# A change to a kernel

A Trainium2 kernel in Tile. Each change is traced through the code before it is run; then its result is given, and at the end why.

## The inputs

From the reference program:

~~~python
D_MODEL = 1024
BATCH = 1
SEQ = 1024
DEPTH = 1
CHUNK = 64
HEAD_DIM = 64
N_HEADS_A = 8
N_HEADS_B = 8
WIDTH_A = N_HEADS_A * HEAD_DIM
WIDTH_B = N_HEADS_B * HEAD_DIM
LEFT_CHUNKS = 8
BAND = (LEFT_CHUNKS + 1) * CHUNK
REL_CLIP = 256
N_REL = 2 * REL_CLIP + 1
SB_BLOCK = 128
D_FF = -(-8 * D_MODEL // (3 * 256)) * 256
IN_COLS = 3 * WIDTH_A + 3 * WIDTH_B + 2 * D_MODEL
DEEPNORM_ALPHA = (2 * DEPTH) ** 0.25
DEEPNORM_BETA = (8 * DEPTH) ** -0.25
LN_EPS = 1e-5
kernel_name = "hybrid_chunk_relbias_stickbreaking_deepnorm"
_drawn_inputs = setup_inputs
def setup_inputs(seed: int = 0) -> dict:
    key = jax.random.key(seed)
    ks = jax.random.split(key, 16)
    D = D_MODEL
    x = jax.random.normal(ks[0], (BATCH, SEQ, D), jnp.float32)
    w_in = jax.random.normal(ks[1], (DEPTH, D, IN_COLS), jnp.float32) * D ** -0.5
    col_scale = jnp.concatenate([
        jnp.ones((2 * WIDTH_A,)), jnp.full((WIDTH_A,), DEEPNORM_BETA),
        jnp.ones((2 * WIDTH_B,)), jnp.full((WIDTH_B,), DEEPNORM_BETA),
        jnp.ones((2 * D,))]).astype(jnp.float32)
    w_in = w_in * col_scale
    b_gate = 0.01 * jax.random.normal(ks[2], (DEPTH, 2 * D), jnp.float32)
    rel_bias = 0.1 * jax.random.normal(ks[3], (DEPTH, N_HEADS_A, N_REL), jnp.float32)
    w_proj_a = jax.random.normal(ks[4], (DEPTH, WIDTH_A, D), jnp.float32) * WIDTH_A ** -0.5
    w_proj_b = jax.random.normal(ks[5], (DEPTH, WIDTH_B, D), jnp.float32) * WIDTH_B ** -0.5
    w_out = jax.random.normal(ks[6], (DEPTH, D, D), jnp.float32) * (D ** -0.5 * DEEPNORM_BETA)
    ln1_g = 1.0 + 0.02 * jax.random.normal(ks[7], (DEPTH, D), jnp.float32)
    ln1_b = 0.02 * jax.random.normal(ks[8], (DEPTH, D), jnp.float32)
    w_ffn_in = jax.random.normal(ks[9], (DEPTH, D, 2 * D_FF), jnp.float32) * D ** -0.5
    w_ffn_out = jax.random.normal(ks[10], (DEPTH, D_FF, D), jnp.float32) * (D_FF ** -0.5 * DEEPNORM_BETA)
    ln2_g = 1.0 + 0.02 * jax.random.normal(ks[11], (DEPTH, D), jnp.float32)
    ln2_b = 0.02 * jax.random.normal(ks[12], (DEPTH, D), jnp.float32)
    return {"x": x, "w_in": w_in, "b_gate": b_gate, "rel_bias": rel_bias,
            "w_proj_a": w_proj_a, "w_proj_b": w_proj_b, "w_out": w_out,
            "ln1_g": ln1_g, "ln1_b": ln1_b, "w_ffn_in": w_ffn_in,
            "w_ffn_out": w_ffn_out, "ln2_g": ln2_g, "ln2_b": ln2_b}
def setup_inputs(seed=0):
    import zlib
    import numpy as np
    out = dict(_drawn_inputs(seed))
    spreads = {}
    factors = {'b_gate': 64.0,
     'rel_bias': 8.0,
     'w_proj_a': 3.309,
     'ln1_g': 2.749,
     'ln1_b': 2.86,
     'ln2_g': 7.991,
     'ln2_b': 8.159}
    for name, (base, spread) in spreads.items():
        noise = np.random.default_rng([zlib.crc32(name.encode()), seed]).standard_normal(out[name].shape)
        drawn = base * np.exp(spread * noise) if base else spread * noise
        out[name] = __import__('jax').numpy.asarray(drawn.astype(out[name].dtype))
    for name, factor in factors.items():
        out[name] = (out[name] * factor).astype(out[name].dtype)
    return out
~~~

## The kernel

This version passes the check below. Parts that the changes do not touch are left out, as marked.

~~~python
from contextlib import ExitStack
import numpy as np
import concourse.bacc as _bacc
import concourse.bass as bass
import concourse.tile as tile
from concourse import bass_utils, mybir
from concourse.masks import make_identity
from concourse._compat import with_exitstack
F32 = mybir.dt.float32
F32R = mybir.dt.float32r
AF = mybir.ActivationFunctionType
ALU = mybir.AluOpType
PSUM = bass.MemoryType.PSUM
DRAM = bass.MemoryType.DRAM
P = 128
S = 1024
D = 1024
KT = D // P
DH = 64
N_PAIR = 4
N_REL = 513
D_FF = 2816
NF = D_FF // P
ALPHA = 2.0 ** 0.25
EPS = 1e-5
BIG = 1e30
HW = 512
LO, HI = slice(0, HW), slice(HW, 2 * HW)
LAG = 2
LEAD = ((6, 8, 9, 9, 10, 10, 11, 11, 12, 12, 13, 13), (7, 8, 9, 9, 10, 10, 11, 11, 12, 12, 13, 14))
FILL = (18, 18, 18, 18, 18, 18, 18, 34, 38, 38, 38, 38, 39, 37, 38, 38)
AHEAD = 8
SLOTS = dict(bw=9, pt=4, yt=3, qs=2, kh=2, kl=2, v=2, gt=3, kp=4, op=8, xt=16)
BANKS = dict(mm=2, sc=2, tr=3, pv=1)
@with_exitstack
def hybrid_trunk_kernel(ctx: ExitStack, tc, x, xt, w_first, w_v, w_in, b_gate, rel_bias, w_proj,
                        w_out, ln1_g, ln1_b, ln1_gb, w_ffn_in, w_ffn_out, ln2_g, ln2_b, out):
    nc = tc.nc
    cst = ctx.enter_context(tc.tile_pool(name="cst", bufs=1))
    sml = ctx.enter_context(tc.tile_pool(name="sml", bufs=4))
    ps = ctx.enter_context(tc.tile_pool(name="ps", bufs=1, space=PSUM))
    dr = ctx.enter_context(tc.tile_pool(name="dr", bufs=1, space=DRAM))
    pool = ctx.enter_context(tc.tile_pool(name="slots", bufs=1))
    def slot(tag, name, dtype=F32):
        return pool.tile([P, 1024], dtype, tag=tag, name=name, bufs=SLOTS[tag])
    turn_of = {}
    def cycle(tags, name, dtype=F32):
        turn_of[tags] = turn_of.get(tags, -1) + 1
        return slot(tags[turn_of[tags] % len(tags)], name, dtype)
    QKV = ("qs", "kh", "kl", "v")
    def bank(tag, name):
        return ps.tile([P, HW], F32, tag=tag, name=name, bufs=BANKS[tag])
    def dram(name, n):
        return [dr.tile([P, 1024], F32, name=f"{name}{i}") for i in range(n)]
    mm = nc.tensor.matmul
    tr = nc.tensor.transpose
    dma = nc.sync.dma_start
    ident = cst.tile([P, P], F32, name="ident")
    make_identity(nc, ident)
    neghalf = cst.tile([P, 1], F32, name="neghalf")
    nc.gpsimd.memset(neghalf, -0.5)
    bg = cst.tile([P, 16], F32, name="bg")
    q_dr = [dr.tile([2 * P, S], F32, name=f"q_dr{i}") for i in range(8)]
    k_dr = [dr.tile([2 * P, S], F32, name=f"k_dr{i}") for i in range(8)]
    v_dr = [dr.tile([P, 8192], F32, name=f"v_dr{i}") for i in range(2)]
    y_dr = dram("y_dr", 8)
    g_dr = dram("g_dr", 16)
    m_dr = dram("m_dr", 8)
    n1_dr = dram("n1_dr", 8)
    GROUPS = ((0, 5), (5, 11))
    ORDER = (1, 2, 5, 3, 6, 7, 4)
    s_dr = [{p: dr.tile([P, (q1 - q0) * 1024], F32, name=f"s_dr{g}_{p}") for p in ORDER}
            for g, (q0, q1) in enumerate(GROUPS)]
    rel_dr = dr.tile([8, 896], F32, name="rel_dr")
    def split(dst_h, dst_l, src):
        return (nc.scalar.copy(dst_h, src),
                nc.vector.tensor_tensor(dst_l, src, dst_h.bitcast(F32), ALU.subtract))
    def mm3(acc, pairs):
        n = len(pairs)
        i = 0
        for lh, ll, rh, rl in pairs:
            mm(acc, lh, rh, start=(i == 0), stop=False)
            mm(acc, lh, rl, start=False, stop=False)
            i += 1
            mm(acc, ll, rh, start=False, stop=(i == n))
    def prep_left(W, nm, src, tag="op", raw="gt"):
        L = W["L"] = slot(raw, f"wL{nm}")
        dma(L, src)
        W["hl"] = split_w(L, f"wl{nm}", tag)
    def split_w(raw, nm, tag):
        h = slot(tag, f"{nm}h", F32R)
        l = slot(tag, f"{nm}l", F32R)
        split(h, l, raw)
        return h, l
    def prep_right(W, nm, src, tag, tag_a=None, swap=False):
        W["R"] = slot("gt", f"wR{nm}")
        dma(W["R"], src)
        right_sums_b(W, nm, tag)
        right_sums_a(W, nm, tag_a or tag, swap)
    def right_sums_b(W, nm, tag):
        sub = ALU.subtract
        L, R = W["L"], W["R"]
        ta = slot("kp", f"ta{nm}")
        tb = slot("kp", f"tb{nm}")
        nc.vector.tensor_tensor(ta[:, LO], R[:, LO], L[:, LO], sub)
        nc.vector.tensor_tensor(tb[:, LO], R[:, HI], ta[:, LO], sub)
        nc.vector.tensor_tensor(tb[:, HI], L[:, HI], tb[:, LO], sub)
        W["hb"] = split_w(tb, f"wb{nm}", tag)
        W["ta"] = ta
    def right_sums_a(W, nm, tag, swap=False):
        R, ta = W["R"], W["ta"]
        a, b = (LO, HI) if swap else (HI, LO)
        nc.vector.tensor_tensor(ta[:, HI], R[:, a], R[:, b], ALU.subtract)
        W["ha"] = split_w(ta, f"wa{nm}", tag)
    def prep_last(W, nm, tag):
        c = slot(tag, f"wc{nm}", F32R)
        split(c[:, LO], c[:, HI], W["R"][:, HI])
        W["c"] = c
    def product(acc, W, ops, p, first):
# ... lines 120 to 127 left out
        for kt in range(4):
            ks = slice(kt * P, (kt + 1) * P)
            rh, rl = ops[p][kt]
            for i, (lw, rx) in enumerate(((wh, rh), (wh, rl), (wl, rh))):
                mm(acc, lw[:, ks], rx, start=(first and kt == i == 0),
                   stop=(kt == 3 and i == 2), skip_group_check=not first)
    added = []
    def pair_steps(nm, W, ops, c, done, xtag="mm"):
        st = {}
        def begin(key, tag, p):
            st[key] = bank(tag, f"{key}{nm}")
            product(st[key], W, ops, p, True)
        def add(dst, src):
            added[:] = [nc.vector.tensor_tensor(dst, src, dst, ALU.add)]
        def p1():
            begin("sx", xtag, 1)
            nc.scalar.copy(c("11"), st["sx"])
        def p2():
            begin("sy", "sc", 2)
            add(c("11"), st["sy"])
            done("11", None)
        def p6():
            product(st["sx"], W, ops, 6, False)
            nc.scalar.copy(c("12"), st["sx"])
        def p5():
            begin("sz", "sc", 5)
            nc.scalar.copy(c("22"), st["sz"])
        def p7():
            product(st["sx"], W, ops, 7, False)
            add(c("22"), st["sx"])
            done("22", None)
        def p3():
            product(st["sz"], W, ops, 3, False)
            add(c("12"), st["sz"])
            done("12", None)
        def p4():
            product(st["sx"], W, ops, 4, False)
            done("21", st["sx"])
        return [p1, p2, p6, p5, p7, p3, p4]
    work = []
    for br in range(2):
        for i in range(4):
            work.append(("qk", br * 4 + i, br * 12 + i, br * 12 + 4 + i))
    V_AT = 5
    work.insert(V_AT, ("v",))
    N_GATE, N_SQUASHED = 5, 4
    work += [("g", j, 24 + j, 32 + j) for j in range(N_GATE)]
    Wa = [dict() for _ in work]
    def left(i):
        prep_left(Wa[i], f"p{i}", w_in[work[i][2]])
    def right(i):
        prep_right(Wa[i], f"p{i}", w_in[work[i][3]], "op")
        prep_last(Wa[i], f"p{i}", "kp")
# ... lines 181 to 183 left out
        for nm in ("s24", "s13"):
# ... lines 185 to 189 left out
    def x_part(k, cs):
        return xraw[k][:, cs]
    warm = cst.tile([P, 256], F32, name="warm")
    nc.vector.memset(warm, 0.0)
    warm_ps = bank("mm", "warm")
    for _ in range(4):
        mm(warm_ps[:, 0:256], warm[:, 0:P], warm, start=True, stop=True)
    xh, xl = [], []
    for k in range(KT):
# ... lines 199 to 202 left out
    def x_in(ks, cs):
        for k in ks:
            dma(xraw[k][:, cs], xt[int(cs == HI), k])
    def split_x(k, cs):
        return split(xh[k][:, cs], xl[k][:, cs], x_part(k, cs))
    def in_order(instructions):
        for ins in instructions:
            tc.keep_in_program_order(ins)
# ... lines 211 to 222 left out
    def s_sums(kt):
        a_lo, a_hi, b_lo, b_hi = (x_part(k, cs) for k in (kt, kt + 4) for cs in (LO, HI))
        s24 = slot("kp", f"s24_{kt}")
        put = nc.vector.tensor_tensor
        put(b_hi, a_hi, b_hi, ALU.add)
        put(s24[:, LO], b_hi, a_lo, ALU.subtract)
        put(s24[:, HI], b_lo, s24[:, LO], ALU.subtract)
        put(b_lo, a_lo, a_hi, ALU.subtract)
        split(*sops["s24", kt], s24)
    def s13_split(kt, cs, src):
        split(*(t[:, cs] for t in sops["s13", kt]), x_part(kt + 4, src))
    def s_op(nm, half):
        return [tuple(t[:, half] for t in sops[nm, kt]) for kt in range(4)]
# ... lines 236 to 239 left out
    def small_inputs():
        rel_sb = cycle(QKV, "rel_sb")[0:8, 0:896]
        rel_in = cycle(QKV, "rel_in")[0:8, 0:N_REL]
        nc.gpsimd.dma_start(rel_in, rel_bias)
        nc.gpsimd.tensor_copy(rel_sb[:, 383:896], rel_in[:, ::-1])
        nc.gpsimd.tensor_copy(rel_sb[:, 0:383], rel_in[:, 512:513].to_broadcast([8, 383]))
        nc.gpsimd.dma_start(rel_dr, rel_sb)
        dma(bg, b_gate)
    def store_hl(d, hi, lo):
        parts = d.rearrange("(p n) c -> n p c", n=2)
        for n, t in enumerate((hi.bitcast(F32), lo)):
            dma(parts[n], t)
    def project_plain(i):
        pair = work[i][1]
        accs = {(side, half.start): bank("pv" if side and half == HI else "tr",
                                         f"plain{side}_{half.start}")
                for half in (LO, HI) for side in range(2)}
        def part(side, half, k, first, last):
            o = (k // 2 % 2) * HW + side * 2 * P + (k % 2) * P
            wh, wl = (t[:, o:o + P] for t in w0hl[k // 4])
            for n, (lw, rx) in enumerate(((wh, xh), (wh, xl), (wl, xh))):
                mm(accs[side, half.start], lw, rx[k][:, half], start=(first and n == 0),
                   stop=(last and n == 2))
        for k in range(KT):
# ... lines 264 to 268 left out
        def take():
            for side, (scale, d) in enumerate(((-0.125, q_dr), (1.0, k_dr))):
                h = cycle(("qs", "kl"), f"hi{side}_{i}", F32R)
                t = cycle(("qs", "kl"), f"lo{side}_{i}")
                for half in (LO, HI):
                    acc = accs[side, half.start]
                    nc.scalar.activation(h[:, half], acc, AF.Copy, scale=scale)
                    nc.vector.scalar_tensor_tensor(t[:, half], acc, scale,
                                                   h[:, half].bitcast(F32),
                                                   ALU.mult, ALU.subtract)
                store_hl(d[pair], h, t)
        return take
    def project(i):
        kind, pair = work[i][:2]
        tl = {}
        def tile_of(side):
            if side not in tl:
                tl[side] = cycle(("qs", "kl") if i < 3 and side == "1" else QKV, f"c{side}_{i}")
            return tl[side]
        def c(name):
            return tile_of(name[1])[:, (LO, HI)[int(name[0]) - 1]]
        def out_qk(side):
            scale = (-0.125 if pair < 4 else 0.125) if side == "1" else 1.0
            t = tl[side]
            h = cycle(QKV, f"hi{side}_{i}", F32R)
            nc.scalar.activation(h, t, AF.Copy, scale=scale)
            nc.vector.scalar_tensor_tensor(t, t, scale, h.bitcast(F32), ALU.mult, ALU.subtract)
            d = (q_dr, k_dr)[side == "2"]
            store_hl(d[pair], h, t)
        def out_g(side):
            col = (int(side) - 1) * 8 + pair
            if pair < N_SQUASHED:
                nc.scalar.activation(tl[side], tl[side], AF.Sigmoid, bias=bg[:, col:col + 1])
            dma(g_dr[2 * pair + int(side) - 1], tl[side])
        out = dict(qk=out_qk, g=out_g)[kind]
        def done(name, acc):
            if name == "21":
                nc.scalar.copy(c("21"), acc)
                out("1")
            elif name == "12":
                out("2")
        return pair_steps(f"p{i}", Wa[i], ops_x, c, done, "pv" if i == 3 else "mm")
    v_src = [[None] * 2 for _ in range(3)]
    v_ops = {}
    def v_load():
        for n, (blk, tags) in enumerate(((0, ("gt", "gt")), (3, ("gt", "kp")), (2, ("kp", "kp")))):
            for h, tag in enumerate(tags):
                v_src[n][h] = slot(tag, f"wv{blk}_{h}")
        again = [slot("kp", "wv1_60"), cycle(QKV, "wv1_61")]
        for n, blk in ((0, 0), (2, 2), (1, 3)):
            for h in range(2):
                dma(v_src[n][h], w_v[blk, h])
        for h in range(2):
            dma(again[h], w_v[1, h])
        v_src.append(again)
    def v_prepare(p):
        put, sub = nc.vector.tensor_tensor, ALU.subtract
        v_ops[p] = []
        for h in range(2):
            X, U, Z, Y = (v_src[n][h] for n in range(4))
            hi, lo = (slot("op", f"v{s}{p}_{h}", F32R) for s in "hl")
            src = {1: X, 2: Z, 5: X, 3: U, 4: Z}.get(p)
            if src is None:
                src = Y if p == 6 else slot("gt", f"wv1_{p}{h}")
# ... lines 333 to 341 left out
    def v_steps():
        bx, by, tiles = [None] * 4, [None] * 4, {}
        def spread(ap):
            return ap.rearrange("p (n c) -> p n c", n=8)
        def tile_of(name, j):
            if (name, j) not in tiles:
                tiles[name, j] = cycle(QKV, f"vc{name}_{j}")
            o = spread(tiles[name, j])
            return o[:, :, 0:DH].bitcast(F32R), o[:, :, DH:P]
        def done(name, j, src):
            hi, lo = tile_of(name, j)
            split(hi, lo, src)
            br, t = int(name in ("12", "22")), j + 4 * int(name[0] == "2")
            dma(v_dr[br][:, t * 1024:(t + 1) * 1024], tiles[name, j])
        def step(p, following):
            accs = by if p in (2, 5, 3) else bx
            first = p in (1, 2, 5)
            def run():
                if following:
                    v_prepare(following)
                if first:
                    for j in range(4):
                        tag = ("mm", "mm", "sc", "sc")[j] if accs is by else ("tr", "tr", "tr", "pv")[j]
                        accs[j] = bank(tag, f"v{p}_{j}")
                for h in range(2):
                    for j in range(4):
                        for i in range(2):
# ... lines 369 to 371 left out
                            for n, (a, b) in enumerate(((xh_, wh), (xh_, wl), (xl_, wh))):
                                mm(accs[j], a, b, start=(first and kt == n == 0),
                                   stop=(kt == 3 and n == 2), skip_group_check=True)
                for j in range(4):
# ... lines 376 to 389 left out
    def aside_work(i):
        if i == 3:
            small_inputs()
        if i in (3, 6):
            sum_wo(i // 6)
        if i >= len(work) - 9:
            store_proj(i - len(work) + 9)
    def run_pairs(steps, left, right, also=lambda i: None, first=2, aside=lambda i: None,
                        then=lambda: None, wide=None, then_right=None, early=lambda: None):
        n = len(steps)
        for j in range(first):
            for p in steps[j][:2]:
# ... lines 402 to 404 left out
        for i in range(n):
            rest = steps[i][2:] if i < first else steps[i]
            for j, p in enumerate(rest):
# ... lines 408 to 419 left out
                if j == 1 and i + 2 < n and wide not in (i + 1, i + 2):
                    left(i + 2)
                aside(i)
            also(i)
    def begin_w(srcs, name, raw, hl, lo_eng, in_turn=False):
# ... lines 425 to 433 left out
            def part(cs):
                for ins in (nc.scalar.copy(hi[:, cs], r[:, cs]),
                            lo_eng.tensor_tensor(lo[:, cs], r[:, cs], hi[:, cs].bitcast(F32),
                                                 ALU.subtract)):
                    if tied:
                        tc.keep_in_program_order(ins)
# ... lines 440 to 446 left out
    def load_w(*args):
        return begin_w(*args)()
    wt_dr = {n: dram(f"wt_dr{n}_", 2) for n in ("t1", "t2", "t3", "t4")}
    wo_src = {n: [w_out[b, j] for j in range(2)] for b, n in enumerate(("11", "12", "21", "22"))}
    def sum_wo(j):
        put, sub = nc.vector.tensor_tensor, ALU.subtract
        x_, y_, z_, u_ = (cycle(QKV, f"wo{n}r{j}") for n in ("11", "12", "21", "22"))
        for t, n in ((x_, "11"), (y_, "12"), (u_, "22"), (z_, "21")):
            dma(t, wo_src[n][j])
        put(x_, y_, x_, sub)
        put(y_, y_, u_, sub)
        put(u_, u_, x_, sub)
        put(z_, z_, u_, sub)
        for t, n in ((x_, "t1"), (y_, "t3"), (u_, "t2"), (z_, "t4")):
            dma(wt_dr[n][j], t)
    wp_dr = [dram(f"wp_dr{i}_", 2) for i in range(8)]
    def store_proj(i):
        br, cc = divmod(i, 4)
        take = lambda name, dtype=F32: cycle(QKV, name, dtype)
        srcs = [(cs, w_proj[2 * cc + j][:, br * HW:(br + 1) * HW])
                for j, cs in enumerate((LO, HI))]
        for d, t in zip(wp_dr[i], load_w(srcs, f"proj{i}", take, take, nc.vector)):
            dma(d, t.bitcast(F32))
    def of(tag):
        return lambda name, dtype=F32: slot(tag, name, dtype)
    def begin_gate(i, lo_eng):
        return begin_w(w_in[24 + (i % 2) * 8 + i // 2], f"g{i}", of("op"), of("op"), lo_eng)
    def gate(i, w, half_way, freed=None):
        gt = slot("gt", f"gate{i}")
        acc = [bank("mm", f"gps{i}_{hf}") for hf in range(1 if freed is None else 2)]
        def part(hf, k):
            ks = slice(k * P, (k + 1) * P)
            for j, (lw, rx) in enumerate(((w[0], xh), (w[0], xl), (w[1], xh))):
                mm(acc[hf], lw[:, ks], rx[k][:, (LO, HI)[hf]], start=(k == j == 0),
                   stop=(k == KT - 1 and j == 2))
                yield 1.0
        def take(hf):
            nc.scalar.copy(gt[:, (LO, HI)[hf]], acc[hf])
        if freed is None:
            for hf in range(2):
                if hf:
                    acc.append(bank("mm", f"gps{i}_1"))
                    half_way()
                for k in range(KT):
# ... lines 491 to 508 left out
    def left_again(i):
        Wa[i]["L"] = slot("gt", f"wLp{i}")
        dma(Wa[i]["L"], w_in[work[i][2]])
# ... lines 512 to 518 left out
    s_sums(2)
    prep_left(Wa[3], "p3", w_in[work[3][2]], raw="kp")
    right_sums_b(Wa[1], "p1", "op")
    s_sums(3)
    def rest_of_start():
        right_sums_a(Wa[1], "p1", "op")
        for kt in range(4):
            s13_split(kt, LO, HI)
        for kt in range(4):
            s13_split(kt, HI, LO)
        prep_last(Wa[1], "p1", "kp")
    def right_or_v(i):
        if i + 1 == V_AT:
            v_load()
            v_prepare(1)
        else:
            right(i + 1)
    run_pairs([v_steps() if i == V_AT else project(i) for i in range(1, len(work))],
              lambda i: left(i + 1) if i > 2 else left_again(3) if i == 2 else None,
              right_or_v, first=3, then=rest_of_start, also=aside_work, wide=V_AT - 1, then_right=2)
    first_gate = 2 * N_GATE
    first_w = begin_gate(first_gate, nc.vector)()
    def load_qk(hd):
        i, h = hd["i"], hd["h"]
        n = 2 * i + h
        rows = slice(h * P, (h + 1) * P)
        for key in ("qs", "kh", "kl"):
            t = hd[key] = slot(key, f"{key}{n}", F32R)
            if key == "qs":
                dma(t.bitcast(F32), q_dr[i][rows])
            else:
                src = k_dr[i][rows].rearrange("(p n) c -> p n c", n=2)
                j = ("kh", "kl").index(key)
                dma(t.bitcast(F32), src[:, j:j + 1].broadcast_to([DH, 2, S]))
        if hd["br"] == 0:
            hd["end_bias"] = rel_bias_tile(hd)
    def load_v(hd):
        n = 2 * hd["i"] + hd["h"]
        t = slot("v", f"v{n}", F32R)
        hd["v"] = t.rearrange("p (t c) -> p t c", t=8)
        src = v_dr[n // 8].rearrange("p (t n c) -> p n t c", t=8, n=8)
        dma(hd["v"].bitcast(F32), src[:, n % 8])
    def scores(name, hd, b, c0, n):
        q = hd["qs"][:, b * P:(b + 1) * P]
        ksl = slice(b * P + c0, b * P + c0 + n)
        sc = bank("sc", name)
        mm(sc[:, 0:n], q, hd["kh"][:, ksl], start=True, stop=False)
        if n == P:
            fill_until(state["t"] + 0.5)
        mm(sc[:, 0:n], q, hd["kl"][:, ksl], start=False, stop=True)
        return sc
    def weight_tiles(nm, g):
        if g == 0:
            return [slot("bw", f"w_{nm}_{i}") for i in range(4)]
        t = [slot("bw", f"w_{nm}_{i}") for i in range(2)]
        return [t[0][:, 0:512], t[0][:, 512:896], t[1][:, 0:256], t[1][:, 256:384]]
    def rel_bias_tile(hd):
        head = hd["n"]
        braw = slot("kp", f"braw{head}")
        src = rel_dr[head:head + 1, 0:640]
        dma(braw[:, 0:640],
            bass.AP(tensor=src.tensor, offset=src.offset, ap=[[1, P], [1, 640]]))
        def end(tied=True):
            bias = hd["bias"] = slot("kp", f"bias{head}")
            ins = nc.scalar.activation(bias[:, 0:640], braw[:, 0:640][:, ::-1], AF.Copy, scale=-1.0)
            if tied:
                tc.keep_in_program_order(ins)
            eng = nc.vector if tied else nc.gpsimd
            eng.memset(bias[0:DH, 576:640], BIG)
            eng.memset(bias[DH:P, 0:DH], BIG)
        return end
    undivided = []
    def flush_soft():
        while undivided:
            undivided.pop()()
    def soft_block(hd, b, s):
        nm = f"a{hd['n']}_{b}"
        bias = hd["bias"]
        w = min(5, 8 - b) * P
        st = sml.tile([P, 4], F32, name=f"st_{nm}", tag="st", bufs=8)
        cuts = [(0, 320), (320, 320)] if w == 640 else [(0, w)]
        for i, (c0, n) in enumerate(cuts):
            sc = scores(f"sc_{nm}_{i}", hd, b, c0, n)
            nc.vector.tensor_tensor_reduce(
                out=s[:, c0:c0 + n], in0=sc[:, 0:n], in1=bias[:, c0:c0 + n],
                op0=ALU.add, op1=ALU.min, scale=1.0,
                scalar=(3.0e38 if i == 0 else st[:, 0:1]), accum_out=st[:, i:i + 1])
        flush_soft()
        m = len(cuts) - 1
        nc.scalar.activation(s[:, 0:w], s[:, 0:w], AF.Exp, bias=st[:, m:m + 1],
                             scale=-1.0, accum_out=st[:, 2:3])
        def divide():
            nc.vector.reciprocal(st[:, 3:4], st[:, 2:3])
            nc.gpsimd.tensor_scalar(s[:, 0:w], s[:, 0:w], st[:, 3:4], 0.0, ALU.mult, ALU.add)
        undivided.append(divide)
    aside = []
    def ident_ps():
        if not aside:
            aside.append(bank("tr", "ident_ps"))
            nc.vector.memset(aside[0], 0.0)
            nc.vector.tensor_copy(aside[0][:, 0:P], ident)
        return aside[0]
    def stick_block(hd, b, be):
        nm = f"b{hd['n']}_{b}"
        flush_soft()
        w = (8 - b) * P
        kp = slot("kp", f"kp_{nm}")
        nc.gpsimd.memset(be[:, 0:1], 0.0)
        c1 = max((4 - b) * P, 320)
        cuts = [(0, c1), (c1, w - c1)] if b < 4 else [(0, w)]
        for c0, n in cuts:
            sc = scores(f"sc_{nm}_{c0}", hd, b, c0, n)
            e = c0 + n
            m0 = max(c0, 1)
            nc.scalar.activation(kp[:, c0:e], sc[:, 0:n], AF.Sigmoid, scale=-1.0)
            nc.scalar.activation(be[:, m0:e], sc[:, m0 - c0:n], AF.Sigmoid)
            if c0 == 0:
                nc.vector.tensor_tensor_scan(kp[:, 0:e], kp[:, 0:e], ident_ps()[:, 0:e], 0.0,
                                             ALU.mult, ALU.add)
            else:
                nc.vector.tensor_tensor_scan(kp[:, c0:e], kp[:, c0:e], ident_ps()[:, 0:n],
                                             kp[:, c0 - 1:c0], ALU.mult, ALU.bypass)
            nc.gpsimd.tensor_tensor(be[:, m0:e], be[:, m0:e], kp[:, m0 - 1:e - 1], ALU.mult)
    later = []
    def value_steps(hd, g, wt):
        br, h = hd["br"], hd["h"]
        reach = (4, 8)[br]
        q0 = 4 * g
        nm = f"{'ab'[br]}{hd['n']}_{g}"
        pv = []
        kbs = [4, 5, 6, 7, 3, 2, 1, 0] if g == 0 else [7, 6, 5, 4]
        steps = []
        for i, kb in enumerate(kbs):
            lo_q = max(q0, kb - reach)
            hi_q = min(q0 + 3, kb)
            n = (hi_q - lo_q + 1) * P
            pts = []
            def turn(tied=False, kb=kb, lo_q=lo_q, hi_q=hi_q, n=n, pts=pts):
                tp = bank("tr", f"tp_{nm}_{kb}")
                for qb in range(lo_q, hi_q + 1):
                    ins = tr(tp[:, (qb - lo_q) * P:(qb - lo_q + 1) * P],
                             wt[qb - q0][:, (kb - qb) * P:(kb - qb + 1) * P], ident)
                    if tied and qb == lo_q:
                        tc.keep_in_program_order(ins)
                pt = slot("pt", f"pt_{nm}_{kb}", F32R)
                split(pt[:, 0:n], pt[:, HW:HW + n], tp[:, 0:n])
                pts.append(pt)
            def mult(i=i, kb=kb, lo_q=lo_q, n=n, pts=pts):
                v = hd["v"]
                if i == 0:
                    pv.append(bank("pv", f"pv_{nm}"))
                last = i == len(kbs) - 1
                cs = slice((lo_q - q0) * P, (lo_q - q0) * P + n)
                pt = pts[0]
                mm(pv[0][:, cs], v[:, kb, :], pt[:, 0:n], start=(i == 0), stop=False)
                if n == P:
                    fill_until(state["t"] + 0.5)
                mm(pv[0][:, cs], v[:, kb, :], pt[:, HW:HW + n], start=False, stop=last)
                if last:
                    yt = hd["yt"]()
                    r = slice(h * DH, (h + 1) * DH)
                    gs = slice(g * HW, (g + 1) * HW)
                    if hd["i"] == 7:
                        nc.scalar.copy(yt[r, gs], pv[0][DH:P])
                        nc.vector.tensor_tensor(yt[r, gs], pv[0][0:DH], yt[r, gs], ALU.add)
                        if h == 1:
                            if g == 0:
                                yh[7], yl[7] = (slot("xt", f"y{p}7", F32R) for p in "hl")
                            last_y[:] = split(yh[7][:, gs], yl[7][:, gs], yt[:, gs])
                    else:
                        if g == 0:
                            hd["yv"] = slot("yt", f"yv_{nm}")
                        yv = hd["yv"]
                        both, other = (yt, yv) if h == 0 else (yv, yt)
                        nc.scalar.copy(both[:, gs], pv[0])
                        dma(other[r, gs], both[(DH, 0)[h]:(P, DH)[h], gs])
                        def add():
                            nc.gpsimd.tensor_tensor(yt[r, gs], yt[r, gs], yv[r, gs], ALU.add)
                            if h == 1 and g == 1:
                                if hd["i"] > 4:
                                    for n, cs in ((6, LO), (8, HI)):
                                        later.append([n, lambda cs=cs: split_y(hd["i"], yt, cs)])
                                else:
                                    dma(y_dr[hd["i"]], yt)
                        later.append([3 + hd["br"], add])
            steps.append((turn, mult))
        return steps
    rest = []
    def fill_all():
# ... lines 708 to 716 left out
        def freed(k):
            if k < 4:
                ends[k] = begin_y(k)
            if 1 < k < 6:
                ends[k - 2](LO)
                pieces.append(lambda: ends[k - 2](HI))
            elif k > 5:
                pieces.pop(0)()
# ... lines 725 to 727 left out
        for cc in range(4):
            if cc < 3:
                end = begin_proj(0, cc + 1)
            for j in range(2):
# ... lines 732 to 736 left out
                for hf, cs in enumerate((LO, HI)):
                    acc = bank("mm", f"yAps{c}_{hf}")
                    if j == 1 and hf == 0 and cc < 3:
                        got.append(end())
                    for k in range(4):
                        ks = slice(j * HW + k * P, j * HW + (k + 1) * P)
                        for n, (lw, rx) in enumerate(((w[0], yh), (w[0], yl), (w[1], yh))):
                            mm(acc, lw[:, ks], rx[k][:, cs], start=(k == n == 0),
                               stop=(k == 3 and n == 2))
                            yield 1.0
# ... lines 747 to 757 left out
            if cc < 3:
                w = got.pop()
    def begin_proj(br, cc):
        hl = [slot("op", f"wy{p}{br}_{cc}", F32R) for p in "hl"]
        for d, t in zip(wp_dr[4 * br + cc], hl):
            dma(t.bitcast(F32), d)
        return lambda: hl
    def begin_gA(c):
        t = slot("gt", f"gA{c}")
        dma(t, g_dr[2 * c])
        return t
    KEEP, kept = 5, {}
    yh, yl, last_y = [None] * 8, [None] * 8, []
    def begin_y(i):
        raw = slot("op", f"yraw{i}")
        dma(raw, y_dr[i])
        return lambda cs: split_y(i, raw, cs)
    def split_y(i, raw, cs):
        if yh[i] is None:
            yh[i] = slot("xt", f"yh{i}", F32R)
            yl[i] = slot("xt", f"yl{i}", F32R)
        hi, lo = yh[i][:, cs], yl[i][:, cs]
        tc.keep_in_program_order(nc.scalar.copy(hi, raw[:, cs]))
        tc.keep_in_program_order(
            nc.gpsimd.tensor_tensor(lo, raw[:, cs], hi.bitcast(F32), ALU.subtract))
    def squash(t, c, br, tie=tc.keep_in_program_order):
        col = br * 8 + c
        if c >= N_SQUASHED:
            tie(nc.scalar.activation(t, t, AF.Sigmoid, bias=bg[:, col:col + 1]))
    fill = fill_all()
    state = dict(t=0.0, done=False)
    def fill_until(t):
        while state["t"] < t and not state["done"]:
            try:
                state["t"] += next(fill)
            except StopIteration:
                state["done"] = True
    heads = []
    for i in range(8):
        ytile = []
        def yt_of(i=i, ytile=ytile):
            if not ytile:
                ytile.append(slot("yt", f"yt{i}"))
            return ytile[0]
        for h in range(2):
            heads.append(dict(br=i // 4, h=h, n=(i % 4) * 2 + h, yt=yt_of, i=i))
    wunits, vsteps = [], []
    for hd in heads:
        for g in range(2):
            box = []
            for j in range(4):
                def unit(hd=hd, g=g, j=j, box=box):
                    if j == 0:
                        box.extend(weight_tiles(f"{'ab'[hd['br']]}{hd['n']}_{g}", g))
                    (soft_block, stick_block)[hd["br"]](hd, 4 * g + j, box[j])
                wunits.append(unit)
            for st in range(8 - 4 * g):
# ... lines 815 to 820 left out
    for hd in heads[:2]:
# ... lines 822 to 824 left out
    for si, (hd, g, st, box) in enumerate(vsteps):
# ... lines 826 to 830 left out
        if pos == 4:
            if hidx < 15:
                load_v(heads[hidx + 1])
            else:
                next_w = begin_proj(1, 3)()
        early = hd["br"] == 0 and st == LAG - 1 and len(pend) == LAG
        if early and g == 1:
            pend.pop(0)()
        if hidx == 7 and pos in (3, 4):
            if pos == 4:
                fill_until(goal + 2)
            goal += pos - 1 + 3 * (pos // 4)
        elif hd["br"] == 0 and pos in (3, 5):
            goal += 4 - pos
        if hd["br"] == 0 and pos == 2:
            fill_until(goal + 0.5)
        tied = False
        while wi < min(hidx * 8 + LEAD[hd["br"]][pos], len(wunits)):
            wunits[wi]()
            wi += 1
            tied = hd["br"] == 1
        if hidx == 7 and pos == 4:
            tied = True
# ... lines 854 to 870 left out
        goal += FILL[hidx] / nhead
        fill_until(goal if hd["br"] == 1 and st == LAG else 0.5 * (last + goal))
        if early and g == 0:
            pend.pop(0)()
        pend.append(mult)
        wait = hd["br"] == 0 and st == LAG
        while len(pend) > LAG + wait:
            pend.pop(0)()
        fill_until(goal)
# ... lines 880 to 885 left out
    OUT = (1, 2, 5, 3, 6, 7, 4)
    KT_ORDER = (2, 3, 1, 0)
    put, sub = nc.vector.tensor_tensor, ALU.subtract
    lanes = dict(s=last_y[:1], v=last_y[1:])
    def tied(lane, ins):
        for before in lanes.get(lane, ()):
            tc.add_manual_dep(ins.ins, before.ins.name, mybir.DependencyInfo(
                mybir.DependencyClass.NoSync, mybir.DependencyReason.DATA), reason="lane")
        lanes[lane] = [ins]
        return ins
    def chain(ins):
        return tied("v", ins)
    def chain_s(ins):
        return tied("s", ins)
    def halve(dst_h, dst_l, src):
        hi, lo = split(dst_h, dst_l, src)
        chain_s(hi)
        chain(lo)
    def plus(dst, src):
        tied("p", nc.gpsimd.dma_start(dst, src, accum_op=ALU.add))
    def x_rows(tt, cs):
        return x[tt * P:(tt + 1) * P, cs]
    def more_acc(tag):
        tt = len(acc_t)
        acc_t.append(slot(tag, f"acc{tt}"))
        if tt > 3:
            dma(acc_t[tt][:, LO], x_rows(tt, LO))
    wo_raw = {}
    def load_wo(p, tag="xt"):
        src = {1: wo_src["11"], 2: wo_src["21"], 3: wo_src["22"], 5: wt_dr["t1"], 6: wt_dr["t2"],
               7: wt_dr["t3"], 4: wt_dr["t4"]}[p]
        wo_raw[p], wo[p] = {}, {}
        for j in (1, 0):
            t = slot(tag, f"wor{p}_{j}")
            wo["last"] = dma(t, src[j])
            wo_raw[p][j] = t
    def wo_split(p, j):
        h, l = (slot("xt", f"wo{n}{p}_{j}", F32R) for n in "hl")
        halve(h, l, wo_raw[p][j])
        wo[p][j] = (h, l)
    def m_split(p, kt):
        src = {1: (4, LO), 2: (0, LO), 4: (0, HI), 5: (4, HI), 3: (0, LO), 6: (0, HI), 7: (4, LO)}[p]
        o = {5: lambda *a: slot("bw", *a), 4: lambda *a: slot("pt", *a)}.get(
            p, lambda *a: cycle(QKV, *a))(f"m{p}_{kt}", F32R)
        halve(o[:, LO], o[:, HI], m_raw[kt + src[0]][:, src[1]])
        m_ops[p][kt] = o
    def sum_3(kt):
        a = m_raw[kt + 4]
        chain(put(a[:, LO], a[:, HI], a[:, LO], sub))
    def sum_1(kt):
        a, b = m_raw[kt + 4], m_raw[kt]
        chain(put(a[:, HI], a[:, HI], b[:, HI], ALU.add))
    def sum_2(kt):
        a, b = m_raw[kt + 4], m_raw[kt]
        chain(put(b[:, HI], b[:, HI], a[:, LO], ALU.add))
    def sum_4(kt):
        b = m_raw[kt]
        chain(put(b[:, LO], b[:, LO], b[:, HI], sub))
        m_split(3, kt)
    def part(f, *args):
        return lambda: f(*args)
    aside = {
        1: [part(m_split, 1, 2)],
        2: [part(m_split, 1, 3)],
# ... lines 950 to 955 left out
    for n, c in enumerate((6, 7, 5, 4, 2, 3, 1, 0)):
# ... lines 957 to 972 left out
        else:
            mA = slot("op", f"mA{c}")
            dma(mA, m_dr[c])
        todo = list(aside.get(n, ()))
        for hf, cs in enumerate((LO, HI)):
            acc = bank(("sc", "mm")[hf], f"yBps{c}_{hf}")
            mm3(acc, [(w[0][:, ks], w[1][:, ks], yh[4 + k][:, cs], yl[4 + k][:, cs])
                      for k, ks in ((k, slice((c % 2) * HW + k * P, (c % 2) * HW + (k + 1) * P))
                                    for k in range(4))])
            for _ in range((len(todo) + 1) // 2 if hf == 0 else len(todo)):
                todo.pop(0)()
            chain(put(gB[:, cs], acc, gB[:, cs], ALU.mult))
# ... lines 985 to 989 left out
    def bcast(src, t):
        dma(t, bass.AP(tensor=src.tensor, offset=src.offset, ap=[[0, P], [1, D]]))
        return t
    marks = {}
    def mark(name, n, t, tie=lambda ins: ins):
        if name not in marks:
            marks[name] = sml.tile([P, 24], F32, name=f"bn{name}", tag="bn")
        st = marks[name]
        tie(nc.vector.bn_stats(st[:, 6 * n:6 * n + 6], t))
        if n == 0:
            tie(nc.vector.tensor_scalar(st[:, 2:3], st[:, 2:3], EPS * D / ALPHA ** 2, None,
                                        ALU.add))
    def statistics(name, n, tie=lambda ins: ins):
        mv = sml.tile([P, 4], F32, name=f"mv{name}", tag="mv")
        tie(nc.vector.bn_aggr(mv[:, 0:2], marks[name][:, 0:6 * n]))
        nc.gpsimd.tensor_tensor(mv[:, 2:3], mv[:, 1:2], neghalf, ALU.pow)
        return mv
    gb_1 = cst.tile([P, 16], F32, name="gb_1")
# ... lines 1008 to 1010 left out
    def scaled(dst, src, k):
        chain_s(nc.scalar.activation(dst, src, AF.Identity, bias=gb_1[:, 8 + k:9 + k],
                                     scale=gb_1[:, k:k + 1]))
    def x1_operands(hf, acc_t, kts=range(4)):
        for kt in kts:
            tps = []
            for k in (kt, kt + 4):
                tp = bank("tr", f"x1ps{hf}_{k}")
                for j in range(4):
                    ins = tr(tp[:, j * P:(j + 1) * P],
                             acc_t[4 * hf + j][:, k * P:(k + 1) * P], ident)
                    if j == k == 0:
                        tc.keep_in_program_order(ins)
                tps.append(tp)
            if hf == 0:
                raw = slot("op", f"x1raw{kt}")
# ... lines 1027 to 1042 left out
    def split_two(src, pa, pb, tags, kt):
        h = cycle(tags, f"x1S{pa}{pb}h_{kt}", F32R)
        l = cycle(tags, f"x1S{pa}{pb}l_{kt}", F32R)
        split(h, l, src)
        ops_1[pa].append((h[:, LO], l[:, LO]))
        ops_1[pb].append((h[:, HI], l[:, HI]))
    def x1_sums(kt):
        raw, low = x1raw[kt], x1low[kt]
        put(raw[:, LO], low[:, LO], raw[:, LO], sub)
        put(low[:, LO], low[:, LO], low[:, HI], ALU.add)
        put(low[:, HI], low[:, HI], raw[:, LO], ALU.add)
        split_two(low, 5, 6, ("xt",), kt)
    def x1_more_sums(kt):
        raw, low = x1raw[kt], x1low[kt]
        put(raw[:, HI], raw[:, HI], low[:, HI], sub)
        split_two(raw, 7, 3, QKV, kt)
# ... lines 1059 to 1062 left out
    x_, z_, y_, u_ = (t[:, cs] for t in f_raw[2:] for cs in (LO, HI))
    Wf = [dict() for _ in range(NF)]
    def left_f(f):
        prep_left(Wf[f], f"f{f}", w_ffn_in[f], "op")
    def right_f(f):
        prep_right(Wf[f], f"f{f}", w_ffn_in[NF + f], "bw", swap=True)
        if f > 1:
            prep_last(Wf[f], f"f{f}", "op")
    def plain_half(half, x1, between=lambda: None):
        accs = []
        for key, tag in (("hl", "mm"), ("hr", "sc")):
            accs.append(bank(tag, f"plain{key}_{half.start}f"))
            wh, wl = Wf[0][key]
            mm3(accs[-1], [(wh[:, k * P:(k + 1) * P], wl[:, k * P:(k + 1) * P], *x1[k])
                           for k in (0, 4, 1, 5, 2, 6, 3, 7)])
            if key == "hl":
                between()
        gt0, h0 = first_h
        nc.scalar.activation(gt0[:, half], accs[0], AF.Silu)
        nc.vector.tensor_tensor(h0[:, half], accs[1], gt0[:, half], ALU.mult)
    more_x1 = [lambda kt=kt: x1_sums(kt) for kt in range(4)]
    def next_x1():
        more_x1.pop(0)()
    def plain_rest():
        plain_half(HI, ops_21 + ops_1[4], lambda: [x1_more_sums(kt) for kt in range(4)])
        h_tiles[0] = first_h[1]
    def up_steps(f):
        tl = {}
        def c(name):
            if name == "12":
                if "h" not in tl:
                    tl["h"] = cycle(("yt", "yt", "yt", "bw"), f"h{f}")
                return tl["h"][:, LO]
            if "t" not in tl:
                tl["t"] = slot(("yt", "yt", "bw")[f] if f < 3 else "kp", f"gt{f}")
            return tl["t"][:, LO if name == "11" else HI]
        def done(name, acc):
            if name == "11":
                nc.scalar.activation(c("11"), c("11"), AF.Silu)
            elif name == "12":
                nc.vector.tensor_tensor(c("12"), c("12"), c("11"), ALU.mult)
            elif name == "21":
                h = tl["h"]
                nc.scalar.activation(h[:, HI], acc, AF.Silu)
                nc.vector.tensor_tensor(h[:, HI], h[:, HI], c("22"), ALU.mult)
                h_tiles[f] = h
                if f % 2:
                    pieces.extend(left_sums(f // 2))
        return pair_steps(f"f{f}", Wf[f], ops_1, c, done, "pv" if f == 2 else "mm")
    h_tiles, pieces = {}, []
    SL, last_q = ("op", "op", "op", "kp"), NF // 2 - 1
    def rows_of(v, cs):
        return bass.AP(tensor=v.tensor, offset=v.offset + cs.start,
                       ap=[[0, P], [1, cs.stop - cs.start]])
# ... lines 1117 to 1120 left out
        def out(p, src):
            def piece():
                name = f"sl{q}_{p}"
                o = cycle(SL, name, F32R) if q < 8 else slot("op" if q < last_q else "pt", name, F32R)
                split(o[:, LO], o[:, HI], src)
                dma(s_dr[g][p][:, i * 1024:(i + 1) * 1024], o.bitcast(F32))
            return piece
        def put(dst, in0, in1, op):
            return lambda: nc.vector.tensor_tensor(dst, in0, in1, op)
# ... lines 1130 to 1134 left out
    def next_piece(i):
        if pieces:
            pieces.pop(0)()
    taken = []
    def norm_1(tt):
        mv, t = statistics(f"1_{tt}", 2, chain), acc_t[tt]
        tied("p", nc.gpsimd.tensor_scalar(mv[:, 3:4], mv[:, 0:1], mv[:, 2:3], -1.0,
                                          ALU.mult, ALU.mult))
        return lambda: chain_s(nc.scalar.activation(t, t, AF.Identity, bias=mv[:, 3:4],
                                                    scale=mv[:, 2:3]))
    bx, by = [None] * 4, [None] * 4
    def project_out(p, j):
        accs = by if p in (2, 5, 3) else bx
        first = p in (1, 2, 5)
        if first:
            accs[j] = bank(("tr", "tr", "tr", "pv")[j] if accs is by
                           else ("mm", "mm", "sc", "sc")[j], f"ops{p}_{j}")
        for i, kt in enumerate(KT_ORDER):
            lh, ll = (m_ops[p][kt][:, c + j * P:c + (j + 1) * P] for c in (0, HW))
            wh, wl = (w[:, (LO, HI)[kt % 2]] for w in wo[p][kt // 2])
            for n, (a, b) in enumerate(((lh, wh), (lh, wl), (ll, wh))):
                mm(accs[j], a, b, start=(first and i == n == 0), stop=(i == 3 and n == 2),
                   skip_group_check=not first)
        tt, cs = j + 4 * (p in (5, 7, 4)), (LO, HI)[p in (5, 7, 3, 6)]
# ... lines 1159 to 1168 left out
    def split_f0(n):
        key, t, tag = (("hl", L0, "op"), ("hr", R0, "bw"))[n]
        h, l = Wf[0][key] = [slot(tag, f"wf0{key}{i}", F32R) for i in "hl"]
        halve(h, l, t)
    def split_f1(p):
        src, terms, tag = {1: (x_, (), "op"), 5: (x_, (y_, x_), "bw"), 6: (x_, (u_, x_), "bw"),
                           2: (z_, (), "op"), 4: (z_, (z_, x_), "bw"), 7: (y_, (y_, u_), "bw"),
                           3: (u_, (), "bw")}[p]
        if terms:
            chain(put(src, *terms, sub))
        o = Wf[1].setdefault("all", {})[p] = slot(tag, f"wf1_{p}", F32R)
        halve(o[:, LO], o[:, HI], src)
    def rest_of_acc():
        for _ in range(3):
            more_acc("yt")
        more_acc("bw")
    aside = {
        (1, 0): [part(load_wo, 5), part(load_wo, 3), part(m_split, 2, 0), part(m_split, 4, 0),
                 part(sum_3, 0), part(sum_1, 0)],
# ... lines 1188 to 1233 left out
    def second_half():
        x1_operands(1, acc_t, (0,))
        split_f1(7)
        split_f1(3)
        x1_operands(1, acc_t, (1, 2, 3))
        for tt in range(4, 8):
            dma(n1_dr[tt], acc_t[tt])
        Wf[2]["hl"] = split_w(Wf[2]["L"], "wlf2", "bw")
        first_h.extend(slot("yt", n) for n in ("gt0", "h0"))
# ... lines 1243 to 1249 left out
    RIGHT = (QKV * 2 + ("bw",) * 2, ("bw",) * 9 + QKV * 2)
    steps = [(g, p) for g in range(len(GROUPS)) for p in ORDER]
    END = len(steps) - 1
# ... lines 1253 to 1256 left out
    def load_rows(tts):
        if "g" not in rows_1:
            rows_1["g"] = slot("bw", "ln1g")
            nc.gpsimd.dma_start(rows_1["g"], rows_of(ln1_g, slice(0, D)))
        for tt in tts:
            rows_1[tt] = slot("bw", f"n{tt}")
            nc.gpsimd.dma_start(rows_1[tt], n1_dr[tt])
    def residual(tt, cs):
        t, g, acc, put = rows_1[tt][:, cs], rows_1["g"][:, cs], acc_t[tt][:, cs], nc.vector.tensor_tensor
        if (tt, cs.start) in based:
            put(t, t, g, ALU.mult)
            put(acc, acc, t, ALU.add)
        else:
            based.add((tt, cs.start))
            put(acc, t, g, ALU.mult)
            put(acc, acc, b1[:, cs], ALU.add)
    RESIDUAL = {2: (0,), 3: (1, 2), 4: (3, 4), 5: (5, 6), 6: (7,)}
    def load_right(g, side):
        q0 = GROUPS[g][0]
        raw[g, side] = [slot(tag, f"wd{side}_{q0 + i}") for i, tag in enumerate(raw_tags[g][side])]
        for i, t in enumerate(raw[g, side]):
            dma(t, w_ffn_out[q0 + i, side])
    def load_left(s):
        g, p = steps[s]
        lefts[s] = [slot("xt", f"sl{g}_{p}_{i}", F32R) for i in range(GROUPS[g][1] - GROUPS[g][0])]
        for i, t in enumerate(lefts[s]):
            dma(t.bitcast(F32), s_dr[g][p][:, i * 1024:(i + 1) * 1024])
    def right_piece(s, i):
        g, p = steps[s]
        sub, put = ALU.subtract, nc.vector.tensor_tensor
        L, R = raw[g, 0][i], raw[g, 1][i] if p not in (1, 2) else None
# ... lines 1288 to 1300 left out
    def prepare(s):
        g = steps[s][0]
        return [lambda i=i: right_piece(s, i) for i in range(GROUPS[g][1] - GROUPS[g][0])]
    def emit(todo, n):
        for _ in range(min(n, len(todo))):
            todo.pop(0)()
    def take_down(t, acc, cs, dst, base=None):
        nc.vector.scalar_tensor_tensor(t[:, dst], acc[:, cs], 1 / ALPHA,
                                       (t if base is None else base)[:, dst], ALU.mult, ALU.add)
    bx, by = [None] * 4, [None] * 4
# ... lines 1311 to 1337 left out
    def mark_2(tt, n, c0, c1):
        mark(f"2_{tt}", n, acc_t[tt][:, c0:c1])
    def norm_2_split(tt, n):
        (g, b), t, mv = norm2, acc_t[tt], statistics(f"2_{tt}", n)
        rows = out[tt * P:(tt + 1) * P]
        nc.vector.scalar_tensor_tensor(t, t, mv[:, 0:1], g, ALU.subtract, ALU.mult)
        nc.scalar.activation(t[:, HI], t[:, HI], AF.Copy, scale=mv[:, 2:3])
        nc.gpsimd.dma_start(rows[:, HI], t[:, HI], accum_op=ALU.add)
        def rest():
            nc.vector.scalar_tensor_tensor(t[:, LO], t[:, LO], mv[:, 2:3], b[:, LO],
                                           ALU.mult, ALU.add)
            dma(rows[:, LO], t[:, LO])
        return rest
    def norm_2(tt, n, lone):
        (g, b), t, mv = norm2, acc_t[tt], statistics(f"2_{tt}", n)
        for cs in (LO, HI) if tt == 7 else (slice(0, D),):
            nc.vector.scalar_tensor_tensor(t[:, cs], t[:, cs], mv[:, 0:1], g[:, cs],
                                           ALU.subtract, ALU.mult)
            if lone:
                nc.vector.scalar_tensor_tensor(t[:, cs], t[:, cs], mv[:, 2:3], b[:, cs],
                                               ALU.mult, ALU.add)
            else:
                nc.scalar.activation(t[:, cs], t[:, cs], AF.Copy, scale=mv[:, 2:3])
                nc.gpsimd.tensor_tensor(t[:, cs], t[:, cs], b[:, cs], ALU.add)
            dma(out[tt * P:(tt + 1) * P, cs], t[:, cs])
# ... lines 1363 to 1420 left out
def granules(w):
    k, n = w.shape[0] // P, w.shape[1] // P
    return np.ascontiguousarray(w.reshape(k, P, n, P).transpose(2, 1, 0, 3).reshape(n, P, k * P))
# ... lines 1424 to 1444 left out
def kernel(**inputs):
    arrs = layout(inputs)
    nc = _bacc.Bacc("TRN2", target_bir_lowering=False, num_devices=1,
                     dynamic_dma_scratch_size=1024)
    ap = {n: nc.dram_tensor(f"in_{n}_dram", a.shape, mybir.dt.from_np(a.dtype),
                            kind="ExternalInput").ap() for n, a in arrs.items()}
    o = nc.dram_tensor("out_0_dram", (1, S, D), F32, kind="ExternalOutput").ap()
    with tile.TileContext(nc) as tc:
        hybrid_trunk_kernel(tc, **ap, out=o[0])
    r = bass_utils.run_bass_kernel_spmd(
        nc, [{f"in_{n}_dram": a for n, a in arrs.items()}], core_ids=[0])
    return np.ascontiguousarray(r.results[0]["out_0_dram"][:, ::-1, :])
~~~

## The check

Each version is built for the chip and then run in the instruction-level simulator with its race detector on. The run must end, and the outputs must be finite and agree with the reference within bounds. A version can fail by a data race, a semaphore race, a deadlock, NaN or inf, wrong values, a read of memory that it has not written, or a refusal by the build. The simulator fills memory that was never written with NaN and refuses most reads of bytes that still belong to an earlier tile. Tile gives a tile its slot at its first write; tiles of one tag take their slots in the order in which the code first writes them, while other ready work may be reordered; a deadlock over slots is found when the kernel is built.

## Change 1, to the kernel above

~~~diff
--- before.py
+++ after.py
@@ -31,7 +31,7 @@
 FILL = (18, 18, 18, 18, 18, 18, 18, 34, 38, 38, 38, 38, 39, 37, 38, 38)
 AHEAD = 8
 SLOTS = dict(bw=9, pt=4, yt=3, qs=2, kh=2, kl=2, v=2, gt=3, kp=4, op=8, xt=16)
-BANKS = dict(mm=2, sc=2, tr=3, pv=1)
+BANKS = dict(mm=2, pv=1, t0=1, t1=1, t2=1, s0=1, s1=1)
 @with_exitstack
 def hybrid_trunk_kernel(ctx: ExitStack, tc, x, xt, w_first, w_v, w_in, b_gate, rel_bias, w_proj,
                         w_out, ln1_g, ln1_b, ln1_gb, w_ffn_in, w_ffn_out, ln2_g, ln2_b, out):
@@ -48,7 +48,11 @@
         turn_of[tags] = turn_of.get(tags, -1) + 1
         return slot(tags[turn_of[tags] % len(tags)], name, dtype)
     QKV = ("qs", "kh", "kl", "v")
+    RINGS = dict(tr=("t0", "t1", "t2"), sc=("s0", "s1"), a=("t0", "s0", "t1", "s1", "t2"))
     def bank(tag, name):
+        if tag in RINGS:
+            turn_of[tag] = turn_of.get(tag, -1) + 1
+            tag = RINGS[tag][turn_of[tag] % len(RINGS[tag])]
         return ps.tile([P, HW], F32, tag=tag, name=name, bufs=BANKS[tag])
     def dram(name, n):
         return [dr.tile([P, 1024], F32, name=f"{name}{i}") for i in range(n)]
@@ -561,7 +565,7 @@
     def scores(name, hd, b, c0, n):
         q = hd["qs"][:, b * P:(b + 1) * P]
         ksl = slice(b * P + c0, b * P + c0 + n)
-        sc = bank("sc", name)
+        sc = bank("sc" if hd["br"] else "a", name)
         mm(sc[:, 0:n], q, hd["kh"][:, ksl], start=True, stop=False)
         if n == P:
             fill_until(state["t"] + 0.5)
@@ -654,7 +658,7 @@
             n = (hi_q - lo_q + 1) * P
             pts = []
             def turn(tied=False, kb=kb, lo_q=lo_q, hi_q=hi_q, n=n, pts=pts):
-                tp = bank("tr", f"tp_{nm}_{kb}")
+                tp = bank("tr" if hd["br"] else "a", f"tp_{nm}_{kb}")
                 for qb in range(lo_q, hi_q + 1):
                     ins = tr(tp[:, (qb - lo_q) * P:(qb - lo_q + 1) * P],
                              wt[qb - q0][:, (kb - qb) * P:(kb - qb + 1) * P], ident)
~~~

### Trace

1. Hunks in order.
   - `BANKS`: tags `tr` (3 bufs) and `sc` (2 bufs) go; `t0 t1 t2 s0 s1` come with one buf each. `mm=2` and `pv=1` stay.
   - `bank`: requests for `tr`, `sc` or `a` pass through `RINGS`, with a counter per ring name kept in `turn_of`.
   - `scores`: ring `a` for `br` 0, ring `sc` for `br` 1.
   - `turn`: ring `a` for `br` 0, ring `tr` for `br` 1.

2. Space and names. Banks are 2+1+1+1+1+1+1 = 8, as 2+2+3+1 = 8 before. A tile is 512 fp32, one 2 KiB bank, and the Trainium skill's PSUM page gives 8 banks per partition, so it fits exactly. `turn_of` is also keyed by tuples in `cycle`; string keys `"tr"`, `"sc"`, `"a"` cannot collide with tuples. `turn_of` is created before any bank is asked for. All other `bank` callers use `mm`, `pv`, `sc` or `tr`, and every one resolves to an entry of `BANKS`.

3. Does the `sc` ring behave as two bufs did? `begin("sy", "sc", 2)` then `begin("sz", "sc", 5)` alternate s0, s1. Where work items run one after another, the next takes s0 after `add(c("11"), st["sy"])` has read it. `sz` ends with `add(c("12"), st["sz"])`. Each holder's last reader precedes the second following request in the code. This closes for the printed callers.

4. Soft heads on ring `a` = t0, s0, t1, s1, t2. A score tile's last reader is `tensor_tensor_reduce` in the same unit. A transpose tile's last reader is `split(pt[:, 0:n], ...)` in the same `turn`. The first five requests take five different banks, the sixth reuses t0. Its earlier holder needs nothing behind the sixth request. Mixed lifetimes are short, so no stall follows among soft blocks alone.

5. Which tile in these rings lives long? `ident_ps` does: `aside.append(bank("tr", "ident_ps"))` is executed once and afterwards `return aside[0]`. Every `stick_block` reads it in a `tensor_tensor_scan`, through `ident_ps()[:, 0:e]` or `ident_ps()[:, 0:n]`. There are 8 heads of 8 blocks, units 64 to 127, so its release depends on the scan of unit 127.

6. What did that cost before? With `tr=3` from one shared pool, `ident_ps` kept one slot and later transposes took whichever of the other two was free. The free-pool choice is what let it work. Now the tag is fixed by count, and each tag has one buf.

7. Which bank does it get? Printed `tr` requests before attention: three in `project_plain` (sides and halves, the fourth is `pv`) and three in `v_steps` at p = 1. The seventh request has turn 6, 6 % 3 = 0, giving t0. Left-out lines could shift the count, but the result is one of t0, t1, t2 in any case, and each is also in ring `a`.

8. When is it first written? At hidx 7 the limit is `hidx * 8 + LEAD[0][pos]`: pos 1 gives 56+8 = 64, pos 2 gives 56+9 = 65. Unit 64, the first stick block, is therefore issued at pos 2. `ident_ps` gets its bank by `nc.vector.memset(aside[0], 0.0)`.

9. Next requests. Head 7 is `br` 0 with 12 value steps; its remaining turns call `bank("a", ...)`. The call of `turn` itself is in left-out lines (854 to 870), but every value step must have one, since `mult` reads `pts[0]`. About ten remain, and any five successive `a` requests cover t0, t1 and t2. One of these transposes thus asks for t0 while `ident_ps` owns it. Even without these, head 8's turns on ring `tr` give t1, t2, t0: the third is blocked.

10. Could the scheduler run ahead until unit 127 and free t0? The blocked transpose reads `wt[qb - q0]`, tiles of tag `bw`, which has 9 slots. Each head takes 4 for g = 0 and 2 for g = 1, and they are released only after their transposes. Heads 8 to 15 need 48 `bw` tiles in order. The blocked transpose keeps its weights, and each later third `tr` request is also blocked behind t0. Slots run out within about two heads, so `be` of unit 127 is never written. Its scores also need `qs`, `kh`, `kl` slots, 2 each, but the `bw` chain is enough.

11. The cycle closes: transpose needs t0; t0 needs the last scan on `ident_ps`; the last stick units need `bw` slots; those need the transpose. Neither reordering nor a different counter value breaks it, because all three t tags are revisited. Nothing in the printed lines releases `ident_ps` early.

12. Remaining places. The `x1ps` transposes and the `sc`/`mm` banks of the last phases come after this point. The operands' engines and PSUM dtypes are unaltered. Tile still orders accesses to each bank, so no race appears first.

13. Weighing: the only fault found is the long-lived `ident_ps` in a single-buf tag inside rotating rings. It is certain on every schedule, and a slot deadlock is expected when the kernel is built.

Verdict before the run: it deadlocks (chance of passing: 3 in 100).

### Result

The version deadlocked.

~~~text
DeadlockException: Deadlock detected!
Tile v9_4742 (needed by I-4743, InstDMACopy from kernel.py::564) is waiting for a slot of tag 'v' of pool 'slots' (bufs=2); all of that tag's slots are held by v7_4214, v8_4463.
Tile qs10_4831 (needed by I-4832, InstDMACopy from kernel.py::552) is waiting for a slot of tag 'qs' of pool 'slots' (bufs=2); all of that tag's slots are held by qs8_4281, qs9_4548.
Tile kh10_4833 (needed by I-4834, InstDMACopy from kernel.py::556) is waiting for a slot of tag 'kh' of pool 'slots' (bufs=2); all of that tag's slots are held by kh8_4283, kh9_4550.
Tile kl10_4835 (needed by I-4836, InstDMACopy from kernel.py::556) is waiting for a slot of tag 'kl' of pool 'slots' (bufs=2); all of that tag's slots are held by kl8_4285, kl9_4552.
Tile tp_a7_0_2_4501 (needed by I-4502, InstMatmult from kernel.py::663) is waiting for a slot of tag 't0' of pool 'ps' (bufs=1); all of that tag's slots are held by ident_ps_4422.
Tile sc_b0_3_0_4556 (needed by I-4557, InstMatmult from kernel.py::569) is waiting for a slot of tag 's0' of pool 'ps' (bufs=1); all of that tag's slots are held by tp_a7_0_1_4528.
Tile w_b0_1_1_4605 (needed by I-4648, InstMemset from kernel.py::630) is waiting for a slot of tag 'bw' of pool 'slots' (bufs=9); all of that tag's slots are held by w_a7_0_0_4173, w_a7_0_1_4174, w_a7_0_2_4175, w_a7_1_0_4327, w_b0_0_0_4409, w_b0_0_1_4410, w_b0_0_2_4411, w_b0_0_3_4412, w_b0_1_0_4604.
Tile sc_b0_5_0_4640 (needed by I-4641, InstMatmult from kernel.py::569) is waiting for a slot of tag 's1' of pool 'ps' (bufs=1); all of that tag's slots are held by tp_a7_1_7_4570.
Tile tp_b0_0_4_4657 (needed by I-4658, InstMatmult from kernel.py::663) is waiting for a slot of tag 't1' of pool 'ps' (bufs=1); all of that tag's slots are held by tp_a7_0_0_4538.
If the tiles on a line above must be live at the same time, raise bufs= for their tag or give some of them another tag.
  line 1456, in kernel: with tile.TileContext(nc) as tc:
~~~

## Trying a fix

Steps 5 to 11 found it: `tp_a7_0_2_4501` waits for `t0`, bufs=1, held by `ident_ps_4422`. This repair keeps that tile's bank out of both transpose rings until the last scan, then returns it, because `project_out` wants three `tr` banks at once.

~~~diff
--- before.py
+++ after.py
@@ -619,5 +619,6 @@
     def ident_ps():
         if not aside:
-            aside.append(bank("tr", "ident_ps"))
+            RINGS.update(tr=("t0", "t1"), a=("t0", "s0", "t1", "s1"))
+            aside.append(bank("t2", "ident_ps"))
             nc.vector.memset(aside[0], 0.0)
             nc.vector.tensor_copy(aside[0][:, 0:P], ident)
@@ -890,4 +891,5 @@
     OUT = (1, 2, 5, 3, 6, 7, 4)
     KT_ORDER = (2, 3, 1, 0)
+    RINGS["tr"] = ("t0", "t1", "t2")
     put, sub = nc.vector.tensor_tensor, ALU.subtract
     lanes = dict(s=last_y[:1], v=last_y[1:])
~~~

`ident_ps` takes `t2` directly, and the remaining transposes and scores use rings of banks whose tiles are read out within the same `turn` or unit. The total stays 8 banks. The first later `tr` request for `t2` waits only for the last scan, which comes earlier in the code. The remaining risk is a left-out request in the down-projection that relied on free choice among three slots; every printed caller fits the rotation, so a pass is likely. Chance of passing: 85 in 100.

The patched version passed the check.

The run confirms that `t2`, withdrawn from `tr` and `a`, holds `ident_ps` without blocking; it was not on a chip. The patch cures the fault for the check. It gives up the fifth bank for the last soft head's remaining transposes. No run tested restoring the `tr` ring alone. "every printed caller fits the rotation" rests partly on left-out lines: those that read the `x1ps`, `project_out` and `v_steps` banks. No other printed place needs mending.

## Why change 1 failed

The rule comes from the stated Tile behaviour and the message: a tile keeps its slot until its last access, here the last scan that reads `ident_ps`, and a request for a one-buffer tag waits for that one slot, whichever other banks are free. Before the change the shared pool `tr=3` protected these lines: `ident_ps` kept one slot and left two interchangeable ones to the transposes, while the scores had `sc=2` to themselves.

On a chip. The build stops while the instructions are being ordered, so no program exists and nothing reaches a chip.

The trace in hindsight. Steps 5 to 9 decided it, with `ident_ps` in `t0` and a soft transpose asking for it; the message names exactly that pair.

The `bw` chain of step 10 shows in the message: `w_b0_1_1`, the sixth tile of the first stick head, is refused, within the two heads that the step allowed.

The other numbers recount: eight banks, turn 6, unit 64 at position 2, 48 `bw` tiles.

Step 9 did not compute which transpose meets `t0`; "any five successive" sufficed. It rested on left-out lines for the call of `turn`, and step 7 allowed for unseen requests; the message bears both out. The fallback in step 9, blocking among head 8's own transposes, was not reached in the message as a separate cause.

The patched version supports the reading of step 13 that `ident_ps` was the only fault: with that tile outside the rotation, the one-buffer rings passed.

To carry over. When a shared pool of slots is split into one-buffer tags picked by a counter, find every tile that outlives one turn of the ring and check whether a later request for its tag must finish before its last reader can run.
